# Conv weight layout in the shared ring, expert prefetch into the other slot pair, later Toeplitz store, and a layer norm pipelined in halves

A Trainium2 kernel in raw Bass, reviewed for correctness before it was run.

## The reference

~~~python
import jax, jax.numpy as jnp
from jax import lax
import numpy as np
D_MODEL = 1024
BATCH = 1
SEQ = 256
DEPTH = 2
GRID_W = 64
EPS = 1e-6
MLA_HEADS = 8
MLA_Q_LORA = 256
MLA_KV_LORA = 128
MLA_NOPE = 64
MLA_ROPE = 32
MLA_V = 64
MLA_QK = MLA_NOPE + MLA_ROPE
ROPE_THETA = 10000.0
Q_BLOCK = 128
NA_HEADS = 8
NA_HD = 64
NA_KH = 8
NA_KW = 16
IN_COLS = MLA_Q_LORA + MLA_KV_LORA + MLA_ROPE + 3 * NA_HEADS * NA_HD
MIX_WIDTH = MLA_HEADS * MLA_V + NA_HEADS * NA_HD
CONV_W = 31
N_EXPERTS = 64
TOP_K = 8
N_GROUPS = 8
TOPK_GROUPS = 4
D_EXPERT = 256
D_SHARED = 256
ROUTED_SCALE = 2.5
MOE_BLOCK = 256
kernel_name = "hybrid_mla_natten_conformer_moe_encoder"
def rms_norm(x, w):
    xf = x.astype(jnp.float32)
    y = xf * lax.rsqrt(jnp.mean(xf * xf, axis=-1, keepdims=True) + EPS)
    return (y * w.astype(jnp.float32)).astype(x.dtype)
def layer_norm(x, w, b):
    xf = x.astype(jnp.float32)
    mu = jnp.mean(xf, axis=-1, keepdims=True)
    var = jnp.mean(jnp.square(xf - mu), axis=-1, keepdims=True)
    y = (xf - mu) * lax.rsqrt(var + EPS)
    return (y * w.astype(jnp.float32) + b.astype(jnp.float32)).astype(x.dtype)
def axial_rope(seq_len, dtype):
    t = jnp.arange(seq_len)
    row = (t // GRID_W).astype(jnp.float32)
    col = (t % GRID_W).astype(jnp.float32)
    n_freq = MLA_ROPE // 4
    inv = ROPE_THETA ** (-jnp.arange(n_freq, dtype=jnp.float32) / n_freq)
    ang = jnp.concatenate([row[:, None] * inv, col[:, None] * inv], axis=-1)
    return jnp.cos(ang).astype(dtype), jnp.sin(ang).astype(dtype)
def rope_tail(x, cos, sin):
    xn, xr = x[..., :-MLA_ROPE], x[..., -MLA_ROPE:]
    half = MLA_ROPE // 2
    x1, x2 = xr[..., :half], xr[..., half:]
    c, s = cos[None, :, None, :], sin[None, :, None, :]
    rot = jnp.concatenate([x1 * c - x2 * s, x1 * s + x2 * c], axis=-1)
    return jnp.concatenate([xn, rot], axis=-1)
def dense_bidirectional_attention(q, k, v, scale):
    B, S, H, Dk = q.shape
    Dv = v.shape[-1]
    nb = S // Q_BLOCK
    q_blocks = q.reshape(B, nb, Q_BLOCK, H, Dk).transpose(1, 0, 2, 3, 4)
    def one_block(qb):
        s = jnp.einsum('bqhd,bkhd->bhqk', qb, k, preferred_element_type=jnp.float32) * scale
        p = jax.nn.softmax(s, axis=-1).astype(v.dtype)
        return jnp.einsum('bhqk,bkhd->bqhd', p, v)
    o = lax.map(one_block, q_blocks)
    return o.transpose(1, 0, 2, 3, 4).reshape(B, S, H * Dv)
def mla_heads(cq, ckv, k_pe, q_a_norm_w, kv_a_norm_w, w_q_b, w_kv_b, q_norm_w, k_norm_w):
    B, S, _ = cq.shape
    cos, sin = axial_rope(S, cq.dtype)
    q = (rms_norm(cq, q_a_norm_w) @ w_q_b).reshape(B, S, MLA_HEADS, MLA_QK)
    kv = (rms_norm(ckv, kv_a_norm_w) @ w_kv_b).reshape(B, S, MLA_HEADS, MLA_NOPE + MLA_V)
    k_nope, v = kv[..., :MLA_NOPE], kv[..., MLA_NOPE:]
    k_pe_h = jnp.broadcast_to(k_pe[:, :, None, :], (B, S, MLA_HEADS, MLA_ROPE))
    k = jnp.concatenate([k_nope, k_pe_h], axis=-1)
    q = rope_tail(rms_norm(q, q_norm_w), cos, sin)
    k = rope_tail(rms_norm(k, k_norm_w), cos, sin)
    return dense_bidirectional_attention(q, k, v, MLA_QK ** -0.5)
def neighbourhood_attention(q, k, v, rpb):
    B, S, H, Dh = q.shape
    rows = S // GRID_W
    kh = min(NA_KH, rows)
    qg = q.reshape(B, rows, GRID_W, H, Dh)
    kg = k.reshape(B, rows, GRID_W, H, Dh)
    vg = v.reshape(B, rows, GRID_W, H, Dh)
    cols = jnp.arange(GRID_W)
    col_start = jnp.clip(cols - NA_KW // 2, 0, GRID_W - NA_KW)
    col_idx = col_start[:, None] + jnp.arange(NA_KW)[None, :]
    col_off = col_idx - cols[:, None] + (NA_KW - 1)
    scale = Dh ** -0.5
    def one_row(r):
        rs = jnp.clip(r - kh // 2, 0, rows - kh)
        q_r = lax.dynamic_index_in_dim(qg, r, axis=1, keepdims=False)
        k_rows = lax.dynamic_slice_in_dim(kg, rs, kh, axis=1)
        v_rows = lax.dynamic_slice_in_dim(vg, rs, kh, axis=1)
        k_win = k_rows[:, :, col_idx]
        v_win = v_rows[:, :, col_idx]
        row_off = rs + jnp.arange(kh) - r + (NA_KH - 1)
        bias = rpb[:, row_off][:, :, col_off].transpose(0, 2, 1, 3)
        s = jnp.einsum('bchd,bicjhd->bhcij', q_r, k_win,
                       preferred_element_type=jnp.float32) * scale
        s = s + bias[None].astype(jnp.float32)
        p = jax.nn.softmax(s.reshape(B, H, GRID_W, kh * NA_KW), axis=-1)
        p = p.reshape(B, H, GRID_W, kh, NA_KW).astype(v.dtype)
        return jnp.einsum('bhcij,bicjhd->bchd', p, v_win)
    o = lax.map(one_row, jnp.arange(rows))
    return o.transpose(1, 0, 2, 3, 4).reshape(B, S, H * Dh)
def attention_mixer(h, w_in, q_a_norm_w, kv_a_norm_w, w_q_b, w_kv_b, mla_q_norm_w,
                    mla_k_norm_w, na_q_norm_w, na_k_norm_w, na_rpb, w_out):
    B, S, _ = h.shape
    p = h @ w_in
    o1 = MLA_Q_LORA
    o2 = o1 + MLA_KV_LORA
    o3 = o2 + MLA_ROPE
    cq, ckv, k_pe, qkv_na = p[..., :o1], p[..., o1:o2], p[..., o2:o3], p[..., o3:]
    mla_out = mla_heads(cq, ckv, k_pe, q_a_norm_w, kv_a_norm_w, w_q_b, w_kv_b,
                        mla_q_norm_w, mla_k_norm_w)
    qkv = qkv_na.reshape(B, S, 3, NA_HEADS, NA_HD)
    q_na = rms_norm(qkv[:, :, 0], na_q_norm_w)
    k_na = rms_norm(qkv[:, :, 1], na_k_norm_w)
    na_out = neighbourhood_attention(q_na, k_na, qkv[:, :, 2], na_rpb)
    return jnp.concatenate([mla_out, na_out], axis=-1) @ w_out
def conformer_conv(h, pw1_w, pw1_b, dw_w, dw_b, ln_w, ln_b, pw2_w, pw2_b):
    a = h @ pw1_w + pw1_b
    g = a[..., :D_MODEL] * jax.nn.sigmoid(a[..., D_MODEL:])
    y = lax.conv_general_dilated(g, dw_w[:, None, :], window_strides=(1,),
                                 padding=[(CONV_W // 2, CONV_W // 2)],
                                 dimension_numbers=('NWC', 'WIO', 'NWC'),
                                 feature_group_count=D_MODEL) + dw_b
    y = jax.nn.silu(layer_norm(y, ln_w, ln_b))
    return y @ pw2_w + pw2_b
def moe_ffn(h, router_w, router_b, w_gate, w_up, w_down, ws_gate, ws_up, ws_down):
    B, S, D = h.shape
    T = B * S
    hf = h.reshape(T, D)
    scores = jax.nn.sigmoid(jnp.dot(hf.astype(jnp.float32), router_w.astype(jnp.float32)))
    sel = scores + router_b.astype(jnp.float32)
    grp = sel.reshape(T, N_GROUPS, N_EXPERTS // N_GROUPS)
    grp_score = lax.top_k(grp, 2)[0].sum(-1)
    _, gidx = lax.top_k(grp_score, TOPK_GROUPS)
    gmask = (gidx[..., None] == jnp.arange(N_GROUPS)).any(axis=-2)
    emask = jnp.repeat(gmask, N_EXPERTS // N_GROUPS, axis=-1)
    _, idx = lax.top_k(jnp.where(emask, sel, -jnp.inf), TOP_K)
    gates = jnp.take_along_axis(scores, idx, axis=-1)
    gates = gates / gates.sum(-1, keepdims=True) * ROUTED_SCALE
    A = T * TOP_K
    flat_e = idx.reshape(A)
    flat_tok = jnp.arange(A, dtype=jnp.int32) // TOP_K
    flat_g = gates.reshape(A)
    order = jnp.argsort(flat_e)
    se, stok, sg = flat_e[order], flat_tok[order], flat_g[order]
    counts = jnp.bincount(flat_e, length=N_EXPERTS)
    padded = (counts + MOE_BLOCK - 1) // MOE_BLOCK * MOE_BLOCK
    pend = jnp.cumsum(padded)
    pstart = pend - padded
    start = jnp.cumsum(counts) - counts
    dest = pstart[se] + jnp.arange(A, dtype=jnp.int32) - start[se]
    n_blocks = A // MOE_BLOCK + N_EXPERTS
    buf_tok = jnp.full((n_blocks * MOE_BLOCK,), T, jnp.int32).at[dest].set(stok)
    buf_g = jnp.zeros((n_blocks * MOE_BLOCK,), jnp.float32).at[dest].set(sg)
    blk_e = jnp.minimum(jnp.searchsorted(pend, jnp.arange(n_blocks) * MOE_BLOCK, side='right'),
                        N_EXPERTS - 1)
    h_pad = jnp.concatenate([hf, jnp.zeros((1, D), hf.dtype)], axis=0)
    def expert_block(y, blk):
        tok, g, e = blk
        xb = h_pad[tok]
        u = jax.nn.silu(xb @ w_gate[e]) * (xb @ w_up[e])
        out = u @ w_down[e]
        return y.at[tok].add(out * g[:, None].astype(out.dtype)), None
    y, _ = lax.scan(expert_block, jnp.zeros((T + 1, D), hf.dtype),
                    (buf_tok.reshape(n_blocks, MOE_BLOCK),
                     buf_g.reshape(n_blocks, MOE_BLOCK), blk_e))
    shared = (jax.nn.silu(hf @ ws_gate) * (hf @ ws_up)) @ ws_down
    return (y[:T] + shared).reshape(B, S, D)
def setup_inputs(seed: int = 0) -> dict:
    key = jax.random.key(seed)
    ks = iter(jax.random.split(key, 48))
    D = D_MODEL
    n_att = (DEPTH + 1) // 2
    n_conv = DEPTH // 2
    def nrm(shape, scale):
        return jax.random.normal(next(ks), shape, jnp.float32) * scale
    def gain(shape):
        return 1.0 + nrm(shape, 0.1)
    return {
        "x": nrm((BATCH, SEQ, D), 1.0),
        "c": nrm((BATCH, D), 1.0),
        "norm1_w": gain((DEPTH, D)),
        "norm2_w": gain((DEPTH, D)),
        "ada_w": nrm((DEPTH, D, 6 * D), 0.5 * D ** -0.5),
        "ada_b": nrm((DEPTH, 6 * D), 0.02),
        "w_in": nrm((n_att, D, IN_COLS), D ** -0.5),
        "q_a_norm_w": gain((n_att, MLA_Q_LORA)),
        "kv_a_norm_w": gain((n_att, MLA_KV_LORA)),
        "w_q_b": nrm((n_att, MLA_Q_LORA, MLA_HEADS * MLA_QK), MLA_Q_LORA ** -0.5),
        "w_kv_b": nrm((n_att, MLA_KV_LORA, MLA_HEADS * (MLA_NOPE + MLA_V)), MLA_KV_LORA ** -0.5),
        "mla_q_norm_w": gain((n_att, MLA_QK)),
        "mla_k_norm_w": gain((n_att, MLA_QK)),
        "na_q_norm_w": gain((n_att, NA_HD)),
        "na_k_norm_w": gain((n_att, NA_HD)),
        "na_rpb": nrm((n_att, NA_HEADS, 2 * NA_KH - 1, 2 * NA_KW - 1), 0.1),
        "w_out": nrm((n_att, MIX_WIDTH, D), MIX_WIDTH ** -0.5),
        "pw1_w": nrm((n_conv, D, 2 * D), D ** -0.5),
        "pw1_b": nrm((n_conv, 2 * D), 0.02),
        "dw_w": nrm((n_conv, CONV_W, D), CONV_W ** -0.5),
        "dw_b": nrm((n_conv, D), 0.02),
        "conv_ln_w": gain((n_conv, D)),
        "conv_ln_b": nrm((n_conv, D), 0.02),
        "pw2_w": nrm((n_conv, D, D), D ** -0.5),
        "pw2_b": nrm((n_conv, D), 0.02),
        "router_w": nrm((DEPTH, D, N_EXPERTS), D ** -0.5),
        "router_b": nrm((DEPTH, N_EXPERTS), 0.01),
        "exp_w_gate": nrm((DEPTH, N_EXPERTS, D, D_EXPERT), D ** -0.5),
        "exp_w_up": nrm((DEPTH, N_EXPERTS, D, D_EXPERT), D ** -0.5),
        "exp_w_down": nrm((DEPTH, N_EXPERTS, D_EXPERT, D), D_EXPERT ** -0.5),
        "sh_w_gate": nrm((DEPTH, D, D_SHARED), D ** -0.5),
        "sh_w_up": nrm((DEPTH, D, D_SHARED), D ** -0.5),
        "sh_w_down": nrm((DEPTH, D_SHARED, D), D_SHARED ** -0.5),
    }
def reference(x, c, norm1_w, norm2_w, ada_w, ada_b, w_in, q_a_norm_w, kv_a_norm_w,
              w_q_b, w_kv_b, mla_q_norm_w, mla_k_norm_w, na_q_norm_w, na_k_norm_w,
              na_rpb, w_out, pw1_w, pw1_b, dw_w, dw_b, conv_ln_w, conv_ln_b, pw2_w,
              pw2_b, router_w, router_b, exp_w_gate, exp_w_up, exp_w_down,
              sh_w_gate, sh_w_up, sh_w_down):
    c_act = jax.nn.silu(c)
    for l in range(DEPTH):
        mod = (c_act @ ada_w[l] + ada_b[l])[:, None, :]
        sh1, sc1, g1, sh2, sc2, g2 = jnp.split(mod, 6, axis=-1)
        h = rms_norm(x, norm1_w[l]) * (1 + sc1) + sh1
        i = l // 2
        if l % 2 == 0:
            mix = attention_mixer(h, w_in[i], q_a_norm_w[i], kv_a_norm_w[i], w_q_b[i],
                                  w_kv_b[i], mla_q_norm_w[i], mla_k_norm_w[i],
                                  na_q_norm_w[i], na_k_norm_w[i], na_rpb[i], w_out[i])
        else:
            mix = conformer_conv(h, pw1_w[i], pw1_b[i], dw_w[i], dw_b[i], conv_ln_w[i],
                                 conv_ln_b[i], pw2_w[i], pw2_b[i])
        x = x + g1 * mix
        h = rms_norm(x, norm2_w[l]) * (1 + sc2) + sh2
        x = x + g2 * moe_ffn(h, router_w[l], router_b[l], exp_w_gate[l], exp_w_up[l],
                             exp_w_down[l], sh_w_gate[l], sh_w_up[l], sh_w_down[l])
    return x
_drawn_inputs = setup_inputs
def setup_inputs(seed=0):
    import zlib
    import numpy as np
    out = dict(_drawn_inputs(seed))
    spreads = {}
    factors = {'q_a_norm_w': 2.861,
     'mla_q_norm_w': 2.894,
     'mla_k_norm_w': 2.871,
     'pw1_b': 4.246,
     'dw_b': 3.382,
     'conv_ln_b': 7.346,
     'pw2_b': 3.669}
    for name, (base, spread) in spreads.items():
        noise = np.random.default_rng([zlib.crc32(name.encode()), seed]).standard_normal(out[name].shape)
        drawn = base * np.exp(spread * noise) if base else spread * noise
        out[name] = __import__('jax').numpy.asarray(drawn.astype(out[name].dtype))
    for name, factor in factors.items():
        out[name] = (out[name] * factor).astype(out[name].dtype)
    return out
~~~

## The kernel before

This version passed the check below.

Parts that the change does not touch are left out, as marked.

~~~python
from contextlib import ExitStack, contextmanager
import concourse.bass as bass
from concourse import mybir
P = 128
F32 = mybir.dt.float32
F32R = mybir.dt.float32r
I32 = mybir.dt.int32
ALU = mybir.AluOpType
ACT = mybir.ActivationFunctionType
AX = mybir.AxisListType.X
D = 1024
KC = D // P
T = 256
TT = T // P
EPS = 1e-6
Q_LORA, KV_LORA, ROPE = 256, 128, 32
HEADS, NOPE, HDV = 8, 64, 64
QK_W = NOPE + ROPE
IN_COLS = Q_LORA + KV_LORA + ROPE + 3 * HEADS * HDV
NA0 = Q_LORA + KV_LORA + ROPE
GRID_W, NA_KH, NA_KW = 64, 8, 16
ROWS = T // GRID_W
RPB_H, RPB_W = 2 * NA_KH - 1, 2 * NA_KW - 1
TOE = 2 * GRID_W - 1
CONV_W = 31
PAD = CONV_W // 2
E_N, FF, GROUPS, GROUPS_ON = 64, 256, 8, 4
PER_G = E_N // GROUPS
SCALE_R = 2.5
SLOTS = 64
TOP_K = 8
MAIN_PAIRS = E_N // 2
MAX_MORE = (T * TOP_K) // SLOTS
TAIL_STEPS = MAX_MORE // 4
NX = MAX_MORE + 2
NB = E_N + NX
SLOT_W = KC * 2 * FF + 2 * D
ADA_N = 2 * D
ADA_G = 6 * D // ADA_N
NEG = -1.0e30
C_ID = 0
C_TRI = C_ID + P
C_STRICT = C_TRI + P
C_SLOT = C_STRICT + E_N
C_BLK = C_SLOT + SLOTS
C_GLT = C_BLK + NX
C_EIDX = C_GLT + GROUPS * GROUPS
C_COS = C_EIDX + 1
C_SIN = C_COS + TT * ROPE
C_WIN = C_SIN + TT * ROPE
C_N = C_WIN + GRID_W
# ... lines 52 to 58 left out
def build_encoder(nc, x, c, norm1_w, norm2_w, ada_w, ada_b, w_in, q_a_norm_w, kv_a_norm_w,
# ... lines 60 to 64 left out
    with ctx:
        def sb(name, shape, dt=F32):
            return ctx.enter_context(nc.sbuf_tensor(name, shape, dt))
        banks = [ctx.enter_context(nc.psum_tensor(f"bank{i}", [P, 512], F32)) for i in range(8)]
        con = sb("con", [P, C_N])
        ident = con[:, C_ID:C_ID + P]
        X = sb("X", [P, TT, D])
        hT = sb("hT", [P, KC, T])
        ring = sb("ring", [P, 4 * SLOT_W])
        W = sb("W", [P, 15232])
# ... lines 75 to 80 left out
        AB = sb("AB", [P, 2, 2, 2, KC])
# ... lines 82 to 88 left out
        def sem(name):
            s = sem_stack[-1].enter_context(nc.semaphore(phase_tag[0] + name))
# ... lines 91 to 108 left out
        def carve(n):
# ... lines 110 to 112 left out
            return W[:, a:a + n]
        def slot(s):
            return ring[:, s * SLOT_W:(s + 1) * SLOT_W]
        mod_dram = nc.dram_tensor("mod_scratch", [2, 6 * D], F32).ap()
        toe_dram = nc.dram_tensor("toeplitz_scratch", [HEADS * RPB_H, GRID_W, GRID_W], F32).ap()
# ... lines 118 to 122 left out
        XN = W[:, 0:TT * D].rearrange("p (t d) -> p t d", t=TT)
# ... lines 124 to 165 left out
        def load_gate_up(sp, l, u, experts, sems):
            for b in range(2):
                dst = slot(2 * u + b)[:, 0:2 * KC * FF].rearrange("p (m k f) -> p m k f", m=2, k=KC)
                for w, src in enumerate((exp_w_gate, exp_w_up)):
                    sp.dma_start(dst[:, w], src[l, bass.ds(experts[b], 1)].rearrange("o (p k) f -> p (o k) f", k=KC)
                                 ).then_inc(sems[b], 16)
        def load_down(sp, l, u, experts, sems):
            for b in range(2):
                dst = slot(2 * u + b)[:, 2 * KC * FF:].rearrange("p (j n) -> p j n", j=2)
                sp.dma_start(dst, exp_w_down[l, bass.ds(experts[b], 1)].rearrange("o (f j) n -> f (o j) n", j=2)
                             ).then_inc(sems[b], 16)
        def load_first_pair(sp, l, n):
            load_gate_up(sp, l, n, [2 * n, 2 * n + 1], [first_gu[l][n]] * 2)
            load_down(sp, l, n, [2 * n, 2 * n + 1], [first_dn[l][n]] * 2)
        ada_in = [sem(f"ada_in{i}") for i in range(3)]
        ada_done, row_copied, row_stored = sem("ada_done"), sem("row_copied"), sem("row_stored")
        mod_in, ab_step, c_rep_ready = sem("mod_in"), sem("ab_step"), sem("c_rep_ready")
        row0 = gate_bc[:, 0:ADA_N // 4]
        c_rep0 = gate_bc[:, 512:768].rearrange("p (k m) -> p k m", k=KC)
        nw = small[:, 208:240].rearrange("p (w l k) -> p w l k", w=2, l=2)
        bcol = small[:, 240:336].rearrange("p (l j k) -> p l j k", l=2, j=6)
        mcol = small[:, 336:432].rearrange("p (l j k) -> p l j k", l=2, j=6)
        csil = small[:, 432:440]
        mod_groups = mod_dram.rearrange("l (j q n) -> (l j) q n", j=ADA_G, q=4)
        def ada_buf(n):
            return slot(0 if n >= 4 * KC else 3)[:, n % 3 * ADA_N:(n % 3 + 1) * ADA_N]
        def load_units(sp, n0, n1):
            for n in range(n0, n1):
                g, k = divmod(n, KC)
                l, j = divmod(g, ADA_G)
                if n >= 3:
                    sp.wait_ge(ada_done, n - 2)
                sp.dma_start(ada_buf(n),
                             ada_w[l].rearrange("(p k) n -> p k n", k=KC)[:, k, j * ADA_N:(j + 1) * ADA_N]
                             ).then_inc(ada_in[n % 3], 16)
        def multiply_units(pe, n0, n1, bank, c_rep):
# ... lines 202 to 230 left out
        c_silu = sem("c_silu")
        toe_zeroed, toe_in, toe_stored = sem("toe_zeroed"), sem("toe_in"), sem("toe_stored")
        vecs_in = sem("vecs_in")
        win_in, wqkv_in = sem("win_in"), sem("wqkv_in")
        ccol = small[:, 8:16]
        QK_AT = TT * IN_COLS + TT * 384 + 3 * T
        toe = W[0:HEADS * RPB_H, QK_AT + GRID_W * GRID_W:QK_AT + GRID_W * GRID_W + TOE + 1]
        skew = W[0:HEADS * RPB_H, QK_AT:QK_AT + GRID_W * GRID_W].rearrange("p (c k) -> p c k", c=GRID_W)
        toe_skewed = sem("toe_skewed")
        WIN = ring[:, 0:KC * IN_COLS].rearrange("p (k n) -> p k n", k=KC)
        WQB = ring[:, KC * IN_COLS:KC * IN_COLS + 2 * 768].rearrange("p (k n) -> p k n", k=2)
        WKVB = ring[:, KC * IN_COLS + 1536:KC * IN_COLS + 1536 + D]
        own_ab = [None]
        with nc.Block() as block:
            @block.sync
            def _(sp):
# ... lines 247 to 253 left out
                for k in range(0, KC, 2):
                    if k == 2:
                        sp.wait_ge(mod_in, 16)
                    sp.dma_start(WIN[:, k:k + 2, :], wv[:, k:k + 2, :]).then_inc(win_in, 16)
                sp.dma_start(WQB, w_q_b[0].rearrange("(k p) n -> p k n", k=2)).then_inc(wqkv_in, 16)
                sp.dma_start(WKVB, w_kv_b[0]).then_inc(wqkv_in, 16)
            @block.gpsimd
            def _(pool):
                pool.memset(eps_half[:, :], -0.5)
                pool.memset(toe, 0.0).then_inc(toe_zeroed, 1)
                pool.wait_ge(toe_zeroed, 1)
                pool.dma_start(toe[:, GRID_W - NA_KW:GRID_W - NA_KW + RPB_W],
                               na_rpb[0].rearrange("h i j -> (h i) j")).then_inc(toe_in, 16)
                pool.wait_ge(toe_in, 16)
                pool.wait_ge(toe_skewed, 1)
                pool.dma_start(toe_dram, skew).then_inc(toe_stored, 16)
            @block.scalar
            def _(act):
                act.wait_ge(c_in, 16)
                act.activation(csil, ccol, ACT.Silu).then_inc(c_silu, 1)
                with nc.allow_non_contiguous_dma("vectors by (p, k)"):
                    act.dma_start(nw[:, 0], norm1_w.rearrange("l (p k) -> p l k", k=KC)).then_inc(vec_in, 16)
                    act.dma_start(nw[:, 1], norm2_w.rearrange("l (p k) -> p l k", k=KC)).then_inc(vec_in, 16)
                    for l in range(2):
                        act.dma_start(bcol[:, l], ada_b[l].rearrange("(j p k) -> p j k", p=P, k=KC)
# ... lines 279 to 282 left out
            def _(dve):
                own = own_ab[0] = Chain(dve, ab_step)
                dve.wait_ge(c_silu, 1)
                dve.tensor_copy(c_rep0, csil.unsqueeze(2).broadcast_to([P, KC, 32])).then_inc(c_rep_ready, 1)
                dve.wait_ge(toe_in, 16)
                last = toe[:, GRID_W - 1:TOE]
                by_query = bass.AP(tensor=last.tensor, offset=last.offset,
                                   ap=[list(last.ap[0]), [-1, GRID_W], [1, GRID_W]])
                dve.tensor_copy(skew, by_query).then_inc(toe_skewed, 1)
                dve.wait_ge(vec_in, 64)
                dve.wait_ge(mod_in, 16)
# ... lines 294 to 298 left out
        def attention():
# ... lines 300 to 315 left out
            CQN = carve(TT * 384).rearrange("p (t n) -> p t n", t=TT)
            cT = carve(3 * T).rearrange("p (c t) -> p c t", c=3)
            assert wpos[0] == QK_AT
            QK = carve(TT * 16 * QK_W).rearrange("p (t r w) -> p t r w", t=TT, r=16)
            V = carve(TT * 512).rearrange("p (t h w) -> p t h w", t=TT, h=HEADS)
            SQ = carve(16 * QK_W)
            CAT = carve(TT * D).rearrange("p (t d) -> p t d", t=TT)
# ... lines 323 to 335 left out
            WOUT = ring[:, 0:KC * D].rearrange("p (k n) -> p k n", k=KC)
            BIAS = ring[:, KC * D:KC * D + TT * HEADS * T].rearrange("p (t h k) -> p t h k", t=TT, h=HEADS)
            assert KC * D + TT * HEADS * T <= KC * IN_COLS
            QKT = slot(3)[0:QK_W, 0:16 * T].rearrange("p (r t) -> p r t", r=16)
            NT = slot(2)[:, 0:8 * T].rearrange("p (r t) -> p r t", r=8)
# ... lines 341 to 350 left out
            PROJ_COLS = [(0, NA0)] + [(NA0 + 512 * i, 512) for i in range(3)]
# ... lines 352 to 354 left out
            MOD_END = 4 * KC
            SC_MLA, SC_NA = QK_W ** -0.5, HDV ** -0.5
            toe_v = toe_dram.rearrange("(h i) c k -> h i c k", h=HEADS)
            HD = [(t, proj[:, t, NA0:NA0 + 1024].rearrange("p (r w) -> p r w", r=16), HDV, naw, False)
# ... lines 359 to 379 left out
            def scale_heads(dve, own, n):
# ... lines 381 to 387 left out
                if latent:
# ... lines 389 to 392 left out
                    tail = v[:, :, NOPE:QK_W]
                    dve.tensor_tensor(rope_a, tail, co.unsqueeze(1).broadcast_to([P, 16, ROPE]), ALU.mult)
                    dve.tensor_tensor(rope_b[:, :, 0:h2], tail[:, :, h2:ROPE],
                                      si[:, 0:h2].unsqueeze(1).broadcast_to([P, 16, h2]), ALU.mult)
                    own.link(dve.tensor_tensor(rope_b[:, :, h2:ROPE], tail[:, :, 0:h2],
                                               si[:, h2:ROPE].unsqueeze(1).broadcast_to([P, 16, h2]), ALU.mult))
                    last = dve.tensor_tensor(tail, rope_a, rope_b, ALU.add)
                last.then_inc(hd_ready, 1)
            TURN = list(range(8, 12)) + list(range(8))
            def turned_to(i):
                g = TURN[i]
                if g < 8:
                    return QKT[:, 2 * g:2 * g + 2, :], banks[i % 6][0:QK_W, :].rearrange("p (r t) -> p r t", r=2)
                return NT[:, 2 * (g - 8):2 * (g - 8) + 2, :], banks[i % 6][:, :].rearrange("p (r t) -> p r t", r=2)
            with nc.Block() as block:
                @block.sync
                def _(sp):
                    load_units(sp, KC, MOD_END)
                    sp.wait_ge(proj_done, 8)
                    sp.wait_ge(toe_stored, 16)
                    for t in range(TT):
                        for r2 in range(2):
# ... lines 415 to 421 left out
                    sp.wait_ge(s_done, 2 * HEADS)
                    load_first_pair(sp, 0, 1)
                @block.gpsimd
                def _(pool):
                    norm_pool(pool, ns)
                    with nc.allow_non_contiguous_dma("rows for every partition"):
                        pool.dma_start(qkw[:, 0], mla_q_norm_w[0].partition_broadcast(P)).then_inc(vecs_in, 16)
                        pool.dma_start(qkw[:, 1], mla_k_norm_w[0].partition_broadcast(P)).then_inc(vecs_in, 16)
                        pool.dma_start(naw[:, 0], na_q_norm_w[0].partition_broadcast(P)).then_inc(vecs_in, 16)
                        pool.dma_start(naw[:, 1], na_k_norm_w[0].partition_broadcast(P)).then_inc(vecs_in, 16)
                        pool.dma_start(qaw, q_a_norm_w[0].partition_broadcast(P)).then_inc(vecs_in, 16)
                        pool.dma_start(kvaw, kv_a_norm_w[0].partition_broadcast(P)).then_inc(vecs_in, 16)
                    for n in range(len(HD)):
                        pool.wait_ge(hd_ms, n + 1)
                        pool.tensor_tensor(hd_r[n % 2], hd_m[n % 2], eps_half[:, 0:16], ALU.pow).then_inc(hd_rstd, 1)
                        if n == 0:
                            pool.wait_ge(lat_ms, 1)
                            pool.tensor_tensor(lat_r, lat_m, eps_half[:, 0:4].rearrange("p (t a) -> p t a", t=2),
                                               ALU.pow).then_inc(lat_rstd, 1)
                    pool.wait_ge(bias_in, 16 * 2 * TT * HEADS)
                    for t in range(TT):
                        v = BIAS[:, t].rearrange("p h (r c) -> p (h r) c", r=ROWS)
                        pool.tensor_tensor(v, v, con[:, C_WIN:C_WIN + GRID_W].unsqueeze(1)
                                           .broadcast_to([P, HEADS * ROWS, GRID_W]), ALU.add).then_inc(bias_ready, 1)
                @block.scalar
                def _(act):
# ... lines 448 to 458 left out
                    for t in range(TT):
                        act.wait_ge(proj_dve, 2 * t + 1)
                        act.activation(SQ[:, 0:Q_LORA] if t == 0 else SQ[:, 512:512 + Q_LORA], proj[:, t, 0:Q_LORA],
                                       ACT.Square, accum_out=lat_ss[:, t, 0:1]).then_inc(lat_sq, 1)
                        act.activation(SQ[:, 256:384] if t == 0 else SQ[:, 768:896], proj[:, t, Q_LORA:Q_LORA + KV_LORA],
                                       ACT.Square, accum_out=lat_ss[:, t, 1:2]).then_inc(lat_sq, 1)
                    act.wait_ge(toe_stored, 16)
                    act.wait_ge(lat_T, 2)
                    act.copy(cT[:, 2, :], banks[6][:, 0:T]).then_inc(cT_act, 1)
# ... lines 468 to 507 left out
                def _(dve):
# ... lines 509 to 527 left out
                    for t in range(TT):
                        dve.scalar_tensor_tensor(CQN[:, t, 0:Q_LORA], proj[:, t, 0:Q_LORA], lat_r[:, t, 0:1], qaw,
                                                 ALU.mult, ALU.mult)
                        dve.scalar_tensor_tensor(CQN[:, t, Q_LORA:384], proj[:, t, Q_LORA:384], lat_r[:, t, 1:2], kvaw,
                                                 ALU.mult, ALU.mult).then_inc(lat_n, 1)
                    dve.wait_ge(toe_stored, 16)
                    dve.wait_ge(lat_T, 1)
                    dve.tensor_copy(cT[:, 0:2, :], banks[5][:, :].rearrange("p (c t) -> p c t", c=2)).then_inc(cT_dve, 1)
                    head_means(dve, own, 1)
                    scale_heads(dve, own, 1)
                    for t in range(TT):
# ... lines 539 to 542 left out
                        dve.tensor_copy(QK[:, t, 8:16, NOPE:QK_W],
                                        proj[:, t, 384:NA0].unsqueeze(1).broadcast_to([P, 8, ROPE])).then_inc(q_out, 1)
                    dve.wait_ge(con_in, 16)
                    for t in range(TT):
# ... lines 547 to 596 left out
                def _(pe):
                    norm_pe(pe, ns)
                    wait_h(pe, ns)
                    pe.wait_ge(win_in, 64)
                    for t in range(TT):
                        for n, (c0, w) in enumerate(PROJ_COLS):
# ... lines 603 to 718 left out
        def moe(l):
# ... lines 720 to 734 left out
            RW = carve(KC * E_N).rearrange("p (k e) -> p k e", k=KC)
            RB = carve(E_N)
            SG = carve(FF)
            U = carve(FF).rearrange("p (j f) -> p j f", j=2)
            UT = carve(FF).rearrange("p (j s) -> p j s", j=2)
            reused = carve(2 * KC * P)
            SU = reused[:, 0:512].rearrange("p (t j f) -> p t j f", t=TT, j=2)
            SSG = reused[:, 512:1024].rearrange("p (t f) -> p t f", t=TT)
            SUT = reused[:, 1024:1536].rearrange("p (j t) -> p j t", j=2)
# ... lines 744 to 780 left out
            def each_pair(eng, main, tail, total, no_tail=None):
                half = MAIN_PAIRS // 2
                main(0, 0, 0)
                main(1, 1, 0)
                with eng.Fori(1, half) as i:
                    main(i * 2, 0, i)
                    main(i * 2 + 1, 1, i)
                tail(None, None, None)
                more = total(eng)
                with eng.If(more > 0):
                    tail(MAIN_PAIRS, 0, half)
                if no_tail:
                    with eng.If(more < 1):
                        no_tail()
                with eng.If(more > 2):
                    tail(MAIN_PAIRS + 1, 1, half)
                    with eng.Fori(1, TAIL_STEPS) as i:
                        for v in range(2):
                            with eng.If(more > i * 4 + 2 * v):
                                tail(i * 2 + (MAIN_PAIRS + v), v, i + half)
            def total_blocks(eng):
                return eng.value_load(ids[0:1, NX:NX + 1], min_val=0, max_val=NX)
            with nc.Block() as block:
                @block.sync
                def _(sp):
                    sp.dma_start(RW, router_w[l].rearrange("(p k) e -> p k e", k=KC)).then_inc(router_in, 16)
                    with nc.allow_non_contiguous_dma("rows for every partition"):
                        sp.dma_start(RB, router_b[l].partition_broadcast(P)).then_inc(router_in, 16)
                        sp.dma_start(gate_bc[:, :], mod_dram[l, 5 * D:6 * D].partition_broadcast(P)
# ... lines 810 to 813 left out
                    sp.dma_start(shared[:, 2 * KC * FF:].rearrange("p (j n) -> p j n", j=2),
                                 sh_w_down[l].rearrange("(f j) n -> f j n", j=2)).then_inc(sh_in, 16)
                    def load(n, u, e):
                        sp.wait_ge(gu_done, n - 1)
                        load_gate_up(sp, l, u, e, gu_in[2 * u:2 * u + 2])
                        sp.wait_ge(d_done, n * 2 - 2)
                        load_down(sp, l, u, e, dn_in[2 * u:2 * u + 2])
                    def main(n, u, m):
                        if isinstance(n, int):
                            if n == l:
                                load_first_pair(sp, l, n)
                        else:
                            load(n, u, [n * 2, n * 2 + 1])
                    def tail(n, u, m):
                        if n is None:
                            sp.wait_ge(table_ready, 1)
                        else:
                            load(n, u, [sp.value_load(ids[0:1, bass.ds(n * 2 + (b - E_N), 1)],
                                                      min_val=0, max_val=E_N - 1) for b in range(2)])
                    each_pair(sp, main, tail, total_blocks)
                    if l == 0:
                        sp.wait_ge(d_done, 2 * MAIN_PAIRS)
                        with sp.If(total_blocks(sp) > 2):
                            sp.wait_ge(y_done, 1)
                        load_conv_weights(sp, low=False)
                        sp.wait_ge(y_done, 1)
                        load_conv_weights(sp, low=True)
                    else:
                        for t in range(TT):
                            sp.wait_ge(x_done[t], 2)
# ... lines 844 to 1041 left out
                def _(pe):
                    def gather(n, u, half):
                        pe.wait_ge(pick_ready, n + 1)
                        for k in range(4):
# ... lines 1046 to 1134 left out
                    def pair(n, u, m, in_tail=False):
# ... lines 1136 to 1169 left out
                        if isinstance(n, int) and n < 2:
                            pe.wait_ge(first_dn[l][n], 32)
                        else:
                            for b in range(2):
                                pe.wait_ge(dn_in[2 * u + b], m * 16)
                        pe.wait_ge(uT_ready, n + 1)
                        for h in range(2):
                            pe.wait_ge(xg_dve if h else xg_act, n + 2)
                            for j in range(2):
                                for b in range(2):
                                    last = pe.matmul(banks[6 + h][64 * b:64 * b + 64, :], UT[:, j, 64 * b:64 * b + 64],
                                                     down(slot(2 * u + b), j, h), start=(j == 0), stop=(j == 1))
                            last.then_inc(d_done, 1)
                        if in_tail:
                            scatter(n + 1)
                    def tail(n, u, m):
                        if n is not None:
                            pair(n, u, m, in_tail=True)
                    each_pair(pe, pair, tail, total_blocks, lambda: scatter(MAIN_PAIRS))
                    pe.wait_ge(pgb_ready, 1)
                    for b in range(4):
                        last = pe.matmul(banks[b][:, :], zeros[:, :], pick[:, :, :, :].rearrange("p u t q -> p (u t q)"),
                                         start=False, stop=True, skip_group_check=True)
                    last.then_inc(y_done, 1)
        PW1 = ring[:, 0:KC * 2 * D].rearrange("p (k n) -> p k n", k=KC)
        PW2 = ring[:, KC * 2 * D:KC * 3 * D].rearrange("p (k n) -> p k n", k=KC)
        PW1_LOW = 2 * SLOT_W // (2 * D)
        pw1_in, pw2_in = sem("pw1_in"), sem("pw2_in")
        def load_conv_weights(sp, low):
            v = pw1_w[0].rearrange("(p k) n -> p k n", k=KC)
            for k in range(0, PW1_LOW, 2) if low else range(PW1_LOW, KC, 2):
                sp.dma_start(PW1[:, k:k + 2], v[:, k:k + 2]).then_inc(pw1_in, 16)
            if not low:
                sp.dma_start(PW2, pw2_w[0].rearrange("(p k) n -> p k n", k=KC)).then_inc(pw2_in, 16)
        def conv():
            ns = norm_sems("conv_norm")
            names = ("cvec_in gate_in bias_in pads_clear pw1_done sig_ready glu_ready tap_done diag_ready diag_used y_act mean_done "
                     "cen_ready csq_ready var_done var_ready rs_ready yn_ready act_ready pw2_done own_dve ones_set").split()
            (cvec_in, gate_in, bias_in, pads_clear, pw1_done, sig_ready, glu_ready, tap_done, diag_ready, diag_used, y_act, mean_done,
             cen_ready, csq_ready, var_done, var_ready, rs_ready, yn_ready, act_ready, pw2_done, own_dve,
             ones_set) = (sem(n) for n in names)
            wpos[0] = TT * D
            GW = T + 2 * PAD
            G = carve(KC * GW).rearrange("p (m t) -> p m t", m=KC)
            Y = carve(KC * T).rearrange("p (m t) -> p m t", m=KC)
            Ysq = carve(KC * T).rearrange("p (m t) -> p m t", m=KC)
            sig = carve(2 * T).rearrange("p (b t) -> p b t", b=2)
            b1 = carve(2 * KC).rearrange("p (s k) -> p s k", s=2)
# ... lines 1218 to 1220 left out
            var = carve(T)
            rs = carve(T)
            b2 = carve(D)
            gbias = carve(D)
            row = carve(ADA_N // 4)
            c_rep = carve(KC * 32).rearrange("p (k m) -> p k m", k=KC)
            S = hT
            VEC_CHUNKS = 6
            HALF_V = VEC_CHUNKS // 2
            PE_TAPS = (KC - VEC_CHUNKS) * CONV_W
            RING = TT * D // P
            diag = W[:, 0:TT * D].rearrange("p (i c) -> p i c", i=RING)
            MOD_FIRST, MOD_MID, MOD_END = 4 * KC, 5 * KC, 6 * KC
            with nc.Block() as block:
                @block.sync
                def _(sp):
                    with nc.allow_non_contiguous_dma("vectors by (p, k), rows for every partition"):
                        sp.dma_start(b1, pw1_b[0].rearrange("(s p k) -> p s k", s=2, k=KC)).then_inc(cvec_in, 16)
                        sp.dma_start(taps, dw_w[0].rearrange("w (p k) -> p w k", k=KC)).then_inc(cvec_in, 16)
                        for a, src in enumerate((dw_b, conv_ln_w, conv_ln_b)):
                            sp.dma_start(vec[:, a], pk(src[0])).then_inc(cvec_in, 16)
                        sp.dma_start(gbias, ada_b[1, 2 * D:3 * D].partition_broadcast(P)).then_inc(gate_in, 16)
                        sp.dma_start(b2, pw2_b[0].partition_broadcast(P)).then_inc(gate_in, 16)
                        sp.wait_ge(pw1_done, KC)
                        load_units(sp, MOD_FIRST, MOD_END)
                        sp.wait_ge(row_stored, 16 * 5)
                        sp.dma_start(gate_bc[:, :], mod_dram[1, 2 * D:3 * D].partition_broadcast(P)
                                     ).then_inc(gate_in, 16)
                    sp.wait_ge(ada_done, MOD_END)
                    sp.wait_ge(mod_in, 64)
                    load_first_pair(sp, 1, 0)
                @block.gpsimd
                def _(pool):
                    pool.memset(ones, 1.0).then_inc(ones_set, 1)
                    norm_pool(pool, ns)
                    clear_last_phase(pool)
                    pool.memset(G[:, :, 0:PAD], 0.0)
                    pool.memset(G[:, :, PAD + T:GW], 0.0).then_inc(pads_clear, 1)
                @block.scalar
                def _(act):
# ... lines 1261 to 1271 left out
                    for m in range(KC):
# ... lines 1273 to 1275 left out
                        act.activation(sig[:, m % 2], banks[m][:, T:2 * T], ACT.Sigmoid,
                                       bias=b1[:, 1, m:m + 1]).then_inc(sig_ready, 1)
                    for i in range(RING, PE_TAPS):
                        diagonal(i)
                    for c in range(KC - VEC_CHUNKS):
                        m = VEC_CHUNKS + c
                        act.wait_ge(diag_used, (c + 1) * CONV_W)
                        act.activation(Y[:, m], banks[4 + c][:, 0:T], ACT.Identity, bias=vec[:, 0, m:m + 1]
                                       ).then_inc(y_act, 1)
                    row_out(act, 4, banks[3], row)
                    act.wait_ge(cen_ready, 1)
                    act.activation(Ysq, Y, ACT.Square).then_inc(csq_ready, 1)
                    act.wait_ge(var_ready, 1)
                    act.activation(rs, var, ACT.Sqrt).then_inc(rs_ready, 1)
                    for m in range(KC):
                        act.wait_ge(yn_ready, 1)
                        act.activation(S[:, m], Y[:, m], ACT.Silu, bias=vec[:, 2, m:m + 1],
                                       scale=vec[:, 1, m:m + 1]).then_inc(act_ready, 1)
                    row_out(act, 5, banks[3], row)
                    load_mod(act, 1, 3, 5, 6)
                @block.vector
                def _(dve):
                    own = Chain(dve, own_dve)
                    norm_dve(dve, ns, 1, 0)
                    dve.wait_ge(pads_clear, 1)
                    dve.wait_ge(cvec_in, 80)
                    dve.tensor_copy(c_rep, csil.unsqueeze(2).broadcast_to([P, KC, 32])).then_inc(c_rep_ready, 1)
                    def glu(m):
                        dve.wait_ge(sig_ready, m + 1)
                        dve.scalar_tensor_tensor(G[:, m, PAD:PAD + T], banks[m][:, 0:T], b1[:, 0, m:m + 1],
                                                 sig[:, m % 2], ALU.add, ALU.mult).then_inc(glu_ready, 1)
                    def tap(a, w):
                        for j in range(HALF_V):
                            m = HALF_V * a + j
                            if w == 0:
                                ins = dve.tensor_scalar(Y[:, m], G[:, m, 0:T], taps[:, 0, m:m + 1],
                                                        vec[:, 0, m:m + 1], ALU.mult, ALU.add)
                            else:
                                dve.wait_ge(tap_done, HALF_V * (CONV_W * a + w - 1) + j + 1)
                                ins = dve.scalar_tensor_tensor(Y[:, m], G[:, m, w:w + T], taps[:, w, m:m + 1],
# ... lines 1316 to 1321 left out
                        tap(0, w)
                    for m in range(HALF_V, KC - 1):
                        glu(m)
                    dve.wait_ge(glu_ready, VEC_CHUNKS)
                    for w in range(CONV_W):
                        tap(1, w)
                        if w == 3:
                            glu(KC - 1)
                    dve.wait_ge(mean_done, 1)
                    dve.scalar_tensor_tensor(Y, banks[0][:, 0:T].unsqueeze(1).broadcast_to([P, KC, T]), -1.0 / D, Y,
                                             ALU.mult, ALU.add).then_inc(cen_ready, 1)
                    dve.wait_ge(var_done, 1)
                    dve.tensor_scalar(var, banks[1][:, 0:T], 1.0 / D, EPS, ALU.mult, ALU.add).then_inc(var_ready, 1)
                    dve.wait_ge(rs_ready, 1)
                    own.link(dve.reciprocal(rs, rs))
                    dve.tensor_tensor(Y, Y, rs.unsqueeze(1).broadcast_to([P, KC, T]), ALU.mult).then_inc(yn_ready, 1)
                    dve.wait_ge(gate_in, 48)
                    own.link(dve.tensor_tensor(gate_bc[:, :], gate_bc[:, :], gbias, ALU.add))
                    own.link(dve.tensor_tensor(b2, b2, gate_bc[:, :], ALU.mult))
                    for t in range(TT):
                        own.link(dve.tensor_tensor(X[:, t], X[:, t], b2, ALU.add))
                    dve.wait_ge(mod_in, 64)
                    affine(dve, own_ab[0], 1, 1)
                    for t in range(TT):
                        for h in range(2):
                            cols = slice(512 * h, 512 * h + 512)
                            dve.wait_ge(pw2_done, 2 * t + h + 1)
                            tmp = Ysq.rearrange("p m t -> p (m t)")[:, 512 * (2 * t + h):512 * (2 * t + h + 1)]
                            own.link(dve.tensor_tensor(tmp, banks[4 + 2 * t + h][:, :], gate_bc[:, cols], ALU.mult))
                            dve.tensor_tensor(X[:, t, cols], X[:, t, cols], tmp, ALU.add)
                @block.tensor
                def _(pe):
                    norm_pe(pe, ns)
                    wait_h(pe, ns)
                    pe.wait_ge(pw1_in, 64)
                    for m in range(KC):
                        for s in range(2):
                            for k in range(KC):
                                last = pe.matmul(banks[m][:, s * T:(s + 1) * T], PW1[:, k, s * D + m:(s + 1) * D:KC],
                                                 hT[:, k, :], start=(k == 0), stop=(k == KC - 1))
                        last.then_inc(pw1_done, 1)
                    pe.wait_ge(c_rep_ready, 2)
                    pe.wait_ge(pads_clear, 1)
                    pe.wait_ge(ones_set, 1)
                    every = -(-PE_TAPS // (MOD_MID - MOD_FIRST))
                    for i in range(PE_TAPS):
                        c, w = divmod(i, CONV_W)
                        if w == 0:
                            pe.wait_ge(glu_ready, VEC_CHUNKS + c + 1)
                        if i % every == 0:
                            n = MOD_FIRST + i // every
                            multiply_units(pe, n, n + 1, banks[3], c_rep)
                        pe.wait_ge(diag_ready, i + 1)
                        pe.matmul(banks[4 + c][:, 0:T], diag[:, i % RING, :], G[:, VEC_CHUNKS + c, w:w + T],
                                  start=(w == 0), stop=(w == CONV_W - 1)).then_inc(diag_used, 1)
                    for m in range(KC):
                        if m < VEC_CHUNKS:
                            pe.wait_ge(tap_done, HALF_V * (CONV_W * (m // HALF_V + 1) - 1) + m % HALF_V + 1)
                        else:
                            pe.wait_ge(y_act, m - VEC_CHUNKS + 1)
                        last = pe.matmul(banks[0][:, 0:T], ones, Y[:, m], start=(m == 0), stop=(m == KC - 1))
                    last.then_inc(mean_done, 1)
                    multiply_units(pe, MOD_MID, MOD_MID + 3, banks[3], c_rep)
                    pe.wait_ge(csq_ready, 1)
                    for m in range(KC):
                        last = pe.matmul(banks[1][:, 0:T], ones, Ysq[:, m], start=(m == 0), stop=(m == KC - 1))
                    last.then_inc(var_done, 1)
                    multiply_units(pe, MOD_MID + 3, MOD_END, banks[3], c_rep)
                    pe.wait_ge(pw2_in, 16)
                    pe.wait_ge(act_ready, KC)
                    for t in range(TT):
                        for h in range(2):
                            for k in range(KC):
                                last = pe.matmul(banks[4 + 2 * t + h][:, :], S[:, k, t * P:(t + 1) * P],
                                                 PW2[:, k, 512 * h:512 * h + 512], start=(k == 0), stop=(k == KC - 1))
                            last.then_inc(pw2_done, 1)
        with phase("attention"):
            attention()
        with phase("moe0"):
            moe(0)
        with phase("conv"):
            conv()
        with phase("moe1"):
# ... lines 1405 to 1407 left out
def constants():
# ... lines 1409 to 1432 left out
    a[:, C_WIN:C_WIN + GRID_W] = np.where((key >= start) & (key < start + NA_KW), 0.0, NEG)
    return a
_INS = ["x", "c", "norm1_w", "norm2_w", "ada_w", "ada_b", "w_in", "q_a_norm_w", "kv_a_norm_w", "w_q_b", "w_kv_b",
        "mla_q_norm_w", "mla_k_norm_w", "na_q_norm_w", "na_k_norm_w", "na_rpb", "w_out", "pw1_w", "pw1_b", "dw_w",
        "dw_b", "conv_ln_w", "conv_ln_b", "pw2_w", "pw2_b", "router_w", "router_b", "exp_w_gate", "exp_w_up",
        "exp_w_down", "sh_w_gate", "sh_w_up", "sh_w_down"]
def kernel(**inputs):
# ... lines 1440 to 1444 left out
    for name in _INS:
        a = np.ascontiguousarray(inputs[name])
        arrays[f"in_{name}"] = a
        args.append(nc.dram_tensor(f"in_{name}", a.shape, mybir.dt.from_np(a.dtype), kind="ExternalInput").ap())
    arrays["in_consts"] = constants()
    args.append(nc.dram_tensor("in_consts", (P, C_N), F32, kind="ExternalInput").ap())
    args.append(nc.dram_tensor("out_0", (1, T, D), F32, kind="ExternalOutput").ap())
# ... lines 1452 to 1455 left out
~~~

## The change

The change rearranges the weight ring so that the larger part of the first pointwise weight (six of eight chunks) goes into slots 2 and 3, which the first MoE layer frees early. The other two chunks and the second pointwise weight go into slots 0 and 1. The modulation buffers of the conv phase and the early expert load for the second MoE layer move to slots 2 and 3 to match, so both MoE layers now load pair 0 themselves. The store of the skewed bias table moves behind the input projection weights, so that it does not compete with them for DMA time. In the conv tail, centring, squaring, normalising and the last matmul are split so that the Vector, Scalar and Tensor engines overlap, and the modulation matmuls are spread later among the taps.

~~~diff
--- before.py
+++ after.py
@@ -187,9 +187,9 @@
         mcol = small[:, 336:432].rearrange("p (l j k) -> p l j k", l=2, j=6)
         csil = small[:, 432:440]
         mod_groups = mod_dram.rearrange("l (j q n) -> (l j) q n", j=ADA_G, q=4)
         def ada_buf(n):
-            return slot(0 if n >= 4 * KC else 3)[:, n % 3 * ADA_N:(n % 3 + 1) * ADA_N]
+            return slot(2 if n >= 4 * KC else 3)[:, n % 3 * ADA_N:(n % 3 + 1) * ADA_N]
         def load_units(sp, n0, n1):
             for n in range(n0, n1):
                 g, k = divmod(n, KC)
                 l, j = divmod(g, ADA_G)
@@ -264,10 +264,8 @@
                 pool.wait_ge(toe_zeroed, 1)
                 pool.dma_start(toe[:, GRID_W - NA_KW:GRID_W - NA_KW + RPB_W],
                                na_rpb[0].rearrange("h i j -> (h i) j")).then_inc(toe_in, 16)
                 pool.wait_ge(toe_in, 16)
-                pool.wait_ge(toe_skewed, 1)
-                pool.dma_start(toe_dram, skew).then_inc(toe_stored, 16)
             @block.scalar
             def _(act):
                 act.wait_ge(c_in, 16)
                 act.activation(csil, ccol, ACT.Silu).then_inc(c_silu, 1)
@@ -430,8 +428,11 @@
                         pool.dma_start(naw[:, 0], na_q_norm_w[0].partition_broadcast(P)).then_inc(vecs_in, 16)
                         pool.dma_start(naw[:, 1], na_k_norm_w[0].partition_broadcast(P)).then_inc(vecs_in, 16)
                         pool.dma_start(qaw, q_a_norm_w[0].partition_broadcast(P)).then_inc(vecs_in, 16)
                         pool.dma_start(kvaw, kv_a_norm_w[0].partition_broadcast(P)).then_inc(vecs_in, 16)
+                    pool.wait_ge(toe_skewed, 1)
+                    pool.wait_ge(win_in, 64)
+                    pool.dma_start(toe_dram, skew).then_inc(toe_stored, 16)
                     for n in range(len(HD)):
                         pool.wait_ge(hd_ms, n + 1)
                         pool.tensor_tensor(hd_r[n % 2], hd_m[n % 2], eps_half[:, 0:16], ALU.pow).then_inc(hd_rstd, 1)
                         if n == 0:
@@ -819,9 +820,9 @@
                         sp.wait_ge(d_done, n * 2 - 2)
                         load_down(sp, l, u, e, dn_in[2 * u:2 * u + 2])
                     def main(n, u, m):
                         if isinstance(n, int):
-                            if n == l:
+                            if n == 0:
                                 load_first_pair(sp, l, n)
                         else:
                             load(n, u, [n * 2, n * 2 + 1])
                     def tail(n, u, m):
@@ -1190,18 +1191,23 @@
                     for b in range(4):
                         last = pe.matmul(banks[b][:, :], zeros[:, :], pick[:, :, :, :].rearrange("p u t q -> p (u t q)"),
                                          start=False, stop=True, skip_group_check=True)
                     last.then_inc(y_done, 1)
-        PW1 = ring[:, 0:KC * 2 * D].rearrange("p (k n) -> p k n", k=KC)
-        PW2 = ring[:, KC * 2 * D:KC * 3 * D].rearrange("p (k n) -> p k n", k=KC)
-        PW1_LOW = 2 * SLOT_W // (2 * D)
+        PW1_HIGH = 2 * SLOT_W // (2 * D)
+        pw1_high = ring[:, 2 * SLOT_W:4 * SLOT_W].rearrange("p (k n) -> p k n", k=PW1_HIGH)
+        pw1_low = ring[:, 0:(KC - PW1_HIGH) * 2 * D].rearrange("p (k n) -> p k n", n=2 * D)
+        PW2 = ring[:, (KC - PW1_HIGH) * 2 * D:2 * SLOT_W].rearrange("p (k n) -> p k n", k=KC)
+        def PW1(k):
+            return pw1_high[:, k] if k < PW1_HIGH else pw1_low[:, k - PW1_HIGH]
         pw1_in, pw2_in = sem("pw1_in"), sem("pw2_in")
         def load_conv_weights(sp, low):
             v = pw1_w[0].rearrange("(p k) n -> p k n", k=KC)
-            for k in range(0, PW1_LOW, 2) if low else range(PW1_LOW, KC, 2):
-                sp.dma_start(PW1[:, k:k + 2], v[:, k:k + 2]).then_inc(pw1_in, 16)
-            if not low:
+            if low:
+                sp.dma_start(pw1_low, v[:, PW1_HIGH:KC]).then_inc(pw1_in, 16)
                 sp.dma_start(PW2, pw2_w[0].rearrange("(p k) n -> p k n", k=KC)).then_inc(pw2_in, 16)
+            else:
+                for k in range(0, PW1_HIGH, 2):
+                    sp.dma_start(pw1_high[:, k:k + 2], v[:, k:k + 2]).then_inc(pw1_in, 16)
         def conv():
             ns = norm_sems("conv_norm")
             names = ("cvec_in gate_in bias_in pads_clear pw1_done sig_ready glu_ready tap_done diag_ready diag_used y_act mean_done "
                      "cen_ready csq_ready var_done var_ready rs_ready yn_ready act_ready pw2_done own_dve ones_set").split()
@@ -1247,9 +1253,9 @@
                         sp.dma_start(gate_bc[:, :], mod_dram[1, 2 * D:3 * D].partition_broadcast(P)
                                      ).then_inc(gate_in, 16)
                     sp.wait_ge(ada_done, MOD_END)
                     sp.wait_ge(mod_in, 64)
-                    load_first_pair(sp, 1, 0)
+                    load_first_pair(sp, 1, 1)
                 @block.gpsimd
                 def _(pool):
                     pool.memset(ones, 1.0).then_inc(ones_set, 1)
                     norm_pool(pool, ns)
@@ -1282,14 +1288,17 @@
                         act.wait_ge(diag_used, (c + 1) * CONV_W)
                         act.activation(Y[:, m], banks[4 + c][:, 0:T], ACT.Identity, bias=vec[:, 0, m:m + 1]
                                        ).then_inc(y_act, 1)
                     row_out(act, 4, banks[3], row)
-                    act.wait_ge(cen_ready, 1)
-                    act.activation(Ysq, Y, ACT.Square).then_inc(csq_ready, 1)
+                    half = KC // 2
+                    for a in range(2):
+                        act.wait_ge(cen_ready, a + 1)
+                        act.activation(Ysq[:, half * a:half * (a + 1)], Y[:, half * a:half * (a + 1)], ACT.Square
+                                       ).then_inc(csq_ready, 1)
                     act.wait_ge(var_ready, 1)
                     act.activation(rs, var, ACT.Sqrt).then_inc(rs_ready, 1)
                     for m in range(KC):
-                        act.wait_ge(yn_ready, 1)
+                        act.wait_ge(yn_ready, 2 * m // KC + 1)
                         act.activation(S[:, m], Y[:, m], ACT.Silu, bias=vec[:, 2, m:m + 1],
                                        scale=vec[:, 1, m:m + 1]).then_inc(act_ready, 1)
                     row_out(act, 5, banks[3], row)
                     load_mod(act, 1, 3, 5, 6)
@@ -1327,15 +1336,21 @@
                         tap(1, w)
                         if w == 3:
                             glu(KC - 1)
                     dve.wait_ge(mean_done, 1)
-                    dve.scalar_tensor_tensor(Y, banks[0][:, 0:T].unsqueeze(1).broadcast_to([P, KC, T]), -1.0 / D, Y,
-                                             ALU.mult, ALU.add).then_inc(cen_ready, 1)
+                    half = KC // 2
+                    for a in range(2):
+                        Ya = Y[:, half * a:half * (a + 1)]
+                        dve.scalar_tensor_tensor(Ya, banks[0][:, 0:T].unsqueeze(1).broadcast_to([P, half, T]),
+                                                 -1.0 / D, Ya, ALU.mult, ALU.add).then_inc(cen_ready, 1)
                     dve.wait_ge(var_done, 1)
                     dve.tensor_scalar(var, banks[1][:, 0:T], 1.0 / D, EPS, ALU.mult, ALU.add).then_inc(var_ready, 1)
                     dve.wait_ge(rs_ready, 1)
                     own.link(dve.reciprocal(rs, rs))
-                    dve.tensor_tensor(Y, Y, rs.unsqueeze(1).broadcast_to([P, KC, T]), ALU.mult).then_inc(yn_ready, 1)
+                    for a in range(2):
+                        Ya = Y[:, half * a:half * (a + 1)]
+                        dve.tensor_tensor(Ya, Ya, rs.unsqueeze(1).broadcast_to([P, half, T]), ALU.mult
+                                          ).then_inc(yn_ready, 1)
                     dve.wait_ge(gate_in, 48)
                     own.link(dve.tensor_tensor(gate_bc[:, :], gate_bc[:, :], gbias, ALU.add))
                     own.link(dve.tensor_tensor(b2, b2, gate_bc[:, :], ALU.mult))
                     for t in range(TT):
@@ -1356,9 +1371,9 @@
                     pe.wait_ge(pw1_in, 64)
                     for m in range(KC):
                         for s in range(2):
                             for k in range(KC):
-                                last = pe.matmul(banks[m][:, s * T:(s + 1) * T], PW1[:, k, s * D + m:(s + 1) * D:KC],
+                                last = pe.matmul(banks[m][:, s * T:(s + 1) * T], PW1(k)[:, s * D + m:(s + 1) * D:KC],
                                                  hT[:, k, :], start=(k == 0), stop=(k == KC - 1))
                         last.then_inc(pw1_done, 1)
                     pe.wait_ge(c_rep_ready, 2)
                     pe.wait_ge(pads_clear, 1)
@@ -1367,9 +1382,9 @@
                     for i in range(PE_TAPS):
                         c, w = divmod(i, CONV_W)
                         if w == 0:
                             pe.wait_ge(glu_ready, VEC_CHUNKS + c + 1)
-                        if i % every == 0:
+                        if i % every == every - 1 or i == PE_TAPS - 1:
                             n = MOD_FIRST + i // every
                             multiply_units(pe, n, n + 1, banks[3], c_rep)
                         pe.wait_ge(diag_ready, i + 1)
                         pe.matmul(banks[4 + c][:, 0:T], diag[:, i % RING, :], G[:, VEC_CHUNKS + c, w:w + T],
@@ -1381,18 +1396,18 @@
                             pe.wait_ge(y_act, m - VEC_CHUNKS + 1)
                         last = pe.matmul(banks[0][:, 0:T], ones, Y[:, m], start=(m == 0), stop=(m == KC - 1))
                     last.then_inc(mean_done, 1)
                     multiply_units(pe, MOD_MID, MOD_MID + 3, banks[3], c_rep)
-                    pe.wait_ge(csq_ready, 1)
                     for m in range(KC):
+                        pe.wait_ge(csq_ready, 2 * m // KC + 1)
                         last = pe.matmul(banks[1][:, 0:T], ones, Ysq[:, m], start=(m == 0), stop=(m == KC - 1))
                     last.then_inc(var_done, 1)
                     multiply_units(pe, MOD_MID + 3, MOD_END, banks[3], c_rep)
                     pe.wait_ge(pw2_in, 16)
-                    pe.wait_ge(act_ready, KC)
                     for t in range(TT):
                         for h in range(2):
                             for k in range(KC):
+                                pe.wait_ge(act_ready, k + 1)
                                 last = pe.matmul(banks[4 + 2 * t + h][:, :], S[:, k, t * P:(t + 1) * P],
                                                  PW2[:, k, 512 * h:512 * h + 512], start=(k == 0), stop=(k == KC - 1))
                             last.then_inc(pw2_done, 1)
         with phase("attention"):
~~~

## The check

The check is the build for the chip, then a run in the instruction-level simulator with its race detector on. The run must end, and the outputs must be finite and agree with the reference within bounds. The ways it can end:

A. it passes
B. a data race: two accesses to the same memory (SBUF, PSUM or DRAM) that nothing orders, a PSUM bank conflict among them
C. a semaphore race: a wait that different increments can meet, or an increment or clear that is not ordered with a wait and can change what the wait sees
D. deadlock or hang: instructions wait on each other for ever, whether the build finds the cycle, the simulator stops, or the run times out
E. NaN or inf turns up in an output or on the way
F. wrong values: finite, but they differ from the reference by more than the check allows
G. a read of memory that was never written or still holds another tile's data, or an access out of bounds
H. the build refuses the kernel: no space, an operand or instruction that the hardware rules do not allow, or a check of the builder such as low-precision accumulation
I. the chip stops the program with an error

## The review, before the run

**Ring layout.** `SLOT_W` is 8·2·256 + 2·1024 = 6144, so the ring holds 24576 words.
- `PW1_HIGH` is 12288/2048 = 6, and `pw1_high` covers 12288..24576.
- `pw1_low` covers 0..4096, and `PW2` covers 4096..12288, which is 8·1024. Nothing overlaps.
- `PW1(k)` sends k = 6, 7 to `pw1_low[:, 0]` and `[:, 1]`, matching the source `v[:, PW1_HIGH:KC]`.
- `pw1_in` gets three increments of 16 from the high half and one from the low half. `pe.wait_ge(pw1_in, 64)` is therefore the full count, and `pw2_in` still gets 16.

**Loading during moe0.** The high half still waits for `d_done` ≥ 64, and for `y_done` when more than two tail blocks exist. With two or fewer, the only tail pair uses u = 0, which is slots 0 and 1. The low half waits for `y_done`. Both regions are free when written.

**Modulation buffers in conv.** `ada_buf` now uses slot 2 (12288..18432), which holds `pw1_high` chunks 0–2. `sp.wait_ge(pw1_done, KC)` comes before `load_units`, so those reads are over. `PW2` lies outside slot 2.

**Expert prefetch.** `load_first_pair(sp, 1, 1)` writes slots 2 and 3. Slot 2 is released by `ada_done` ≥ 48 and slot 3 by `pw1_done`, while the pw2 matmuls read only slots 0 and 1. In moe, `if n == 0` now loads pair 0 for both layers, and pair 1 comes from attention or conv. Every pair is loaded exactly once. Writing over `PW2` at the start of moe1 relies on the block boundary, as the old code did for slots 2 and 3. `shared` cannot be a ring slot, because the old code already filled all four with no wait against it.

**Toeplitz store.** This deserves the least trust, since the DMA now starts inside attention.
- `QK_AT` is 3904 + 768 + 768 = 5440, so `skew` covers 5440..9536. That is exactly QK (3072) plus V (1024).
- `SQ` starts at 9536 and overlaps only `toe`, whose last reader is the prologue's skew copy. The early ACT squares are safe.
- ACT and DVE wait for `toe_stored` before the `cT` copies, ahead of the visible QK writes. SP waits for it before reading `toe_dram`.
- Pool waits for `toe_skewed` and the full `win_in` count, both produced by the prologue, and issues the store before its `hd_ms` loop. No cycle arises.
- Left-out lines could hide an earlier QK or V write.

**Tap interleave.** `PE_TAPS` is 62 and `every` is 8. The condition fires at i = 7, 15, …, 55 (n = 32..38) and at 61 (n = 39), which gives eight units, each once. Unit 39 precedes the last tap, so `row_out` 4 is still fed. SP loads three units ahead, so no wait closes a loop. Bank 3 was evacuated before `glu_ready` ≥ 7.

**Halved layer norm.**
- `2 * m // KC + 1` is 1 for m = 0..3 and 2 for m = 4..7, and each of `cen_ready`, `csq_ready` and `yn_ready` gets two in-order increments.
- DVE may still read bank 0 for the second half while PE writes bank 1. The Trainium skill's PSUM page makes the bank and quadrant the unit of collision, so different banks are safe.
- DVE rescales Y only after `var_done`, which follows both ACT squares. `rs` is covered by `own.link`.
- ACT's Silu reads half 0 of Y while DVE scales half 1, and the bytes are disjoint.

**Second pointwise.** Each matmul waits for `act_ready` ≥ k + 1 and reads only `S[:, k]`. Banks 4 and 5 were released through `y_act`, 6 and 7 through `glu_ready` ≥ 8. `tmp` over `Ysq` is written after `pw2_done`, long after the variance matmuls.

**Numerics, shapes.** Summation order is unchanged, and the halves are [P, 4, 256] on all operands. Nothing is newly read before it is written.

A 0.89, B 0.04, C 0.01, D 0.02, E 0.005, F 0.015, G 0.01, H 0.01, I 0.00

Forecast: A

## The result

The version passed the check.

## Why

The version passed, so every ordering below held in the simulated run. Which line did the work is read from the code, and the slips named here were not run.

**Ring regions.** `SLOT_W` is 6144. `pw1_high` takes words 12288 to 24576, `pw1_low` 0 to 4096, and `PW2` 4096 to 12288. Besides the conv weight loads and matmuls, three users had to follow this move.
- `ada_buf` now uses slot 2, which holds the first three chunks of `pw1_high`. `sp.wait_ge(pw1_done, KC)` stands before `load_units`, so PE has finished with them. Slot 0 or 1 would also have put ada data over `pw1_low` or `PW2`, and `PW2` is read only at the end of the phase.
- `load_first_pair(sp, 1, 1)` fills slots 2 and 3 after `sp.wait_ge(ada_done, MOD_END)`. Keeping pair 0 here would have written over `PW2` with no wait against the last matmuls.
- `if n == 0:` makes each MoE layer load pair 0 itself, while attention and conv load pair 1. Keeping `n == l` would have loaded pair 1 twice in the second layer and pair 0 never, so PE would have waited on the pair 0 semaphores.

**Counts.** The high part gives three increments of `pw1_in` and the low part one, so the 64 that PE waits for is still the full total. One `pw1_low` DMA per chunk would have let 64 arrive with a chunk missing.

**Release in the first MoE layer.** The high part waits for `d_done` at 64, and also for `y_done` when more than two extra blocks exist. A single extra pair uses slots 0 and 1, and the low part always waits for `y_done`. These are the same two regions as before.

**Toeplitz store.** `skew` covers words 5440 to 9536, which are exactly QK and V. DVE and ACT each wait for `toe_stored` before their `cT` copies, and SP waits before it reads `toe_dram`. The waits printed just before the store are on `toe_skewed` and `win_in`, both raised by the earlier block, so no cycle shows in the printed lines; `norm_pool`, ahead of it in Pool's queue, is left out. Placing the store after the `hd_ms` loop would have risked one: that loop's later trip needs `head_means(dve, own, 1)`, which follows DVE's wait for `toe_stored`.

**Tap interleave.** With `PE_TAPS` 62 and `every` 8, the condition fires at i = 7, 15, …, 55 and at 61. That is units 32 to 38 and then 39. Without `or i == PE_TAPS - 1`, unit 39 would be lost, and `ada_done` could not reach `MOD_END`.

**Halves.** `2 * m // KC + 1` is 1 for m below 4 and 2 from there on. `cen_ready`, `csq_ready` and `yn_ready` each get two increments from one engine in order. Y is rescaled only after `var_done`, which needs both squares. Leaving `yn_ready` at 1 for every m would have let ACT read the second half while DVE wrote it.

**Not settled.** The bodies of `multiply_units`, `row_out`, `norm_pool` and `head_means` and the V copies are left out, so their waits and increments are known only through the pass. What the block end orders is not shown either, and the `PW2` overwrite at the start of the second MoE layer rests on it. The run does not show whether the changes save time.

## On a chip

The pass says nothing about speed or about real timing between queues. By the Trainium skill's SBUF page, descriptors for a DMA issued from Pool can be held up while a Vector instruction in a 2-port mode owns the shared ports, so the later `toe_dram` store might be delayed, and three engines wait on it. No chip run is shown, so whether the overlaps in the conv tail pay off is open.

## The review in hindsight

The forecast was right. The deciding step was to treat the ring as word ranges and carry the new ranges through every user: `ada_buf`, the prefetch of pair 1 in conv, and the pair 0 load in each MoE layer. The count of the tap condition, eight units with 39 at i = 61, closed one possible hang.

The Toeplitz store was rightly named as the least trusted place and checked with addresses: `skew` spans exactly QK and V, and `SQ` meets only `toe`. Whether left-out writers needed the same waits in the old version depends on whether the block end itself waits for that store, and the block end is not printed.

Two steps rest on inference more than on a printed line. One is that `shared` is not a ring slot. The other is that the block boundary protects `PW2` when the second MoE layer starts. The review states both grounds, and the pass agrees with them.

## What to carry to other kernels

When a shared buffer is laid out anew, write the word range of each region and go through every user of the buffer, including prefetches for the next phase and the code that skips a load because an earlier phase made it. When one instruction is split into halves, check that each wait value names the half being read and that the in-place overwrite still follows the last reader of both halves. When a store moves later in a queue, check that nothing ahead of it in that queue depends on work that another engine does after its own wait for the store. After changing when a loop emits work, count the emissions, the last one included.
